# Two adaptive-norm layers: gated linear attention, spatial gating, MLPs, final norm

A Trainium2 kernel in Tile, and a series of changes to it. Each change is traced through the code, then its result is given.

The kernel keeps eight residual tiles `xtiles` of 128 by 1152 in SBUF and works in three token blocks of 384 columns. Weights stream through `w_load` and `w_split`, which turn each into a high and a low part for three-term matmuls; `wpool` and later `rest` hold two split weights each. In the `gla` scope eight heads run through `z_groups`, while the generators `gla_gen` of the two preceding heads advance one `yield` at a time as `cur` and `prev`, and `ada` computes the modulation vectors beside them. Each head leaves a tile `og` in the slots of tag `X`, which `split_og` turns into matmul operands before the residual tiles are loaded back into those slots. The framework orders reads and writes of tiles in code order, and a tile takes its slot at its first write.

## The inputs

The reference program's inputs, by name, type and shape:

~~~text
x_prompt: float32 [1, 128, 1024]
x_sample: float32 [1, 1024, 1024]
state_hgrn: float32 [1, 1, 2, 8, 128, 128]
c: float32 [1, 1024]
c_ctx: float32 [1024]
ada_w: float32 [2, 1024, 6144]
ada_b: float32 [2, 6144]
norm_mix_g: float32 [2, 1024]
norm_mlp_g: float32 [2, 1024]
mlp_w1: float32 [2, 1024, 4096]
mlp_w2: float32 [2, 4096, 1024]
hgrn_w_in: float32 [1, 1024, 5120]
hgrn_lb_logits: float32 [2, 2, 1024]
hgrn_onorm_g: float32 [1, 8, 128]
hgrn_w_out: float32 [1, 1024, 1024]
cm_w_in: float32 [1, 1024, 2048]
cm_ln_g: float32 [1, 1024]
cm_ln_b: float32 [1, 1024]
cm_w_s: float32 [1, 8, 128, 128]
cm_b_s: float32 [1, 8, 128]
cm_w_out: float32 [1, 1024, 1024]
final_norm_g: float32 [1024]
~~~

## The kernel

This version passes the check below. Parts that the changes do not touch are left out, as marked.

~~~python
from contextlib import ExitStack
import concourse.bass as bass
import concourse.tile as tile
from concourse import mybir
from concourse._compat import with_exitstack
F32 = mybir.dt.float32
F32R = mybir.dt.float32r
U8 = mybir.dt.uint8
AF = mybir.ActivationFunctionType
ALU = mybir.AluOpType
PSUM = bass.MemoryType.PSUM
EPS = 1e-6
T = 1152
NC = 9
TB = 384
NTB = 3
KD = 8
V_NORM_MIX = 0
V_NORM_MLP = 16
V_FINAL = 32
V_LN_G = 40
V_LN_B = 48
V_ONORM = 56
V_LOGIT = 64
V_COND = 96
V_ADA_B = 112
V_COLS = 208
def cut(t, off, dims):
    a = t[:]
    return bass.AP(a.tensor, a.offset + off, [list(a.ap[0])] + [list(d) for d in dims])
# ... lines 31 to 55 left out
):
    nc = tc.nc
    const = ctx.enter_context(tc.tile_pool(name="const", bufs=1))
    big = ctx.enter_context(tc.tile_pool(name="big", bufs=1))
    wpool = ctx.enter_context(tc.tile_pool(name="wpool", bufs=2))
    scr = ctx.enter_context(tc.tile_pool(name="scr", bufs=4))
    psum = ctx.enter_context(tc.tile_pool(name="psum", bufs=4, space=PSUM))
    vec_sb = const.tile([128, V_COLS], F32, name="vec_sb")
    nc.sync.dma_start(out=vec_sb, in_=vecs)
    id_sb = const.tile([128, 128], F32, name="id_sb")
    sel_sb = const.tile([128, 6], F32, name="sel_sb")
    pick = const.tile([128, 4], F32R, name="pick")
    mask_sb = const.tile([128, 5, 32], U8, name="mask_sb")
    ones_d = const.tile([128, 128], F32, name="ones_d")
    ones_h = const.tile([128, 128], F32, name="ones_h")
    eps_sb = const.tile([128, 1], F32, name="eps_sb")
    sc32 = const.tile([128, KD, 32], F32, name="sc32")
    sgc = const.tile([128, KD, 2], F32, name="sgc")
    mod = const.tile([128, 2, 48, 2], F32, name="mod")
    amod = const.tile([128, 4, KD, 2], F32, name="amod")
    lb = const.tile([128, 16], F32, name="lb")
    oml = const.tile([128, 16], F32, name="oml")
    lbm = const.tile([128, 16], F32, name="lbm")
# ... lines 79 to 86 left out
    def alloc_x():
        for k in range(KD):
            t = big.tile([128, T], F32, tag="X", name=f"x{k}", bufs=KD)
            xtiles[k] = t
    def ptile(name):
        return big.tile([128, TB], F32R, tag="P", name=name, bufs=48)
    def stile(name, n=TB):
        return scr.tile([128, n], F32, tag="s", name=name)
    def zps(name):
        return psum.tile([128, TB], F32, tag="z", name=name)
    def gps(name):
        return psum.tile([128, TB], F32, tag="g", name=name, bufs=3)
    def ranges(j):
        return [(0, 128, 0), (128, TB, 1)] if j == 0 else [(0, TB, 1)]
    def tbs(j):
        return slice(j * TB, (j + 1) * TB)
    specs = []
# ... lines 104 to 109 left out
    def mlp_specs(l):
        for b in range(8):
            for n in range(4):
                specs.append((w1[l, 4 * b + n], [KD, 128], nc.gpsimd if b == 0 else nc.vector))
            for p in range(4):
                specs.append((w2[l, b, p], [2, 4, 128], nc.gpsimd if b == 7 else nc.vector))
# ... lines 116 to 129 left out
    def w_load():
        i = wstate["load"]
        if i >= len(specs):
            return
        src, shape, _ = specs[i]
        raw = wpool.tile([128] + shape, F32, tag="raw", name="wraw", bufs=2)
        nc.sync.dma_start(out=raw, in_=src)
        raws[i] = raw
        wstate["load"] += 1
    def w_split():
        i = wstate["split"]
        if i >= len(specs):
            return
        if wstate["load"] <= i:
            w_load()
        _, shape, eng = specs[i]
        if wextra:
            wrot[0] = (wrot[0] + 1) % 4
            pool, sfx = (wextra[0], "x") if wrot[0] < 2 else (wpool, "")
        else:
            pool, sfx = wpool, ""
        raw = raws.pop(i)
        hi = pool.tile([128] + shape, F32R, tag="wh" + sfx, name="whi")
        lo = pool.tile([128] + shape, F32R, tag="wl" + sfx, name="wlo")
        nc.scalar.activation(hi, raw, AF.Copy)
        eng.tensor_tensor(out=lo, in0=raw, in1=hi.bitcast(F32), op=ALU.subtract)
        whl[i] = (hi, lo)
        wstate["split"] += 1
        while wstate["load"] < min(len(specs), wstate["split"] + (2 if wextra else 1)):
            w_load()
    def w_next():
        i = wstate["use"]
        wstate["use"] += 1
        while wstate["split"] <= i:
            w_split()
        return whl.pop(i)
    def w_ahead(depth=None):
        d = depth if depth is not None else (3 if wextra else 1)
        n = 0
        while wstate["split"] < wstate["use"] + d and n < 2:
            w_split()
            n += 1
    def mm3(ps, wh, wl, act, n, k0=0, k1=None):
        for k in range(k0, n if k1 is None else k1):
            ah, al = act(k)
            nc.tensor.matmul(ps, wh(k), ah, start=(k == 0), stop=False)
            nc.tensor.matmul(ps, wh(k), al, start=False, stop=False)
            nc.tensor.matmul(ps, wl(k), ah, start=False, stop=(k == n - 1))
    def mm_k(ps, w, act):
        mm3(ps, lambda k: w[0][:, k, :], lambda k: w[1][:, k, :], act, KD)
    def mm_p(ps, w, n2, act):
        mm3(ps, lambda k: w[0][:, n2, k, :], lambda k: w[1][:, n2, k, :], act, 4)
    def split(dst_h, dst_l, src, eng):
        nc.scalar.activation(dst_h, src, AF.Copy)
        eng.tensor_tensor(out=dst_l, in0=src, in1=dst_h.bitcast(F32), op=ALU.subtract)
    ada_pool = [wpool, "raw", 2]
    def ada_load(l, s, k0, per):
        pool, tag, bufs = ada_pool
        raw = pool.tile([128, per, 512], F32, tag=tag, name="adar", bufs=bufs)
        kp, k2 = divmod(k0, 2)
        nc.sync.dma_start(out=raw, in_=ada_w[s, kp, :, k2:k2 + per, :])
        return raw
    def ada_gen(slabs, depth=1, tag="n", per=2):
        todo = [(l, s, k0) for l, s in slabs for k0 in range(0, KD, per)]
        bufs = 1 if tag == "n" else 3
        ahead = [ada_load(*t, per) for t in todo[:depth]]
        ps = None
        for i, (l, s, k0) in enumerate(todo):
            yield
            if k0 == 0:
                ps = psum.tile([128, 512], F32, tag=tag, name="adaps", bufs=bufs)
            raw = ahead.pop(0)
            for k2 in range(per):
                kk = k0 + k2
                g = kk % 4
                nc.tensor.matmul(ps[32 * g:32 * g + 32, :], sc32[:, kk, :], raw[:, k2, :],
                                 start=(kk < 4), stop=(kk >= 4))
            if i + depth < len(todo):
                ahead.append(ada_load(*todo[i + depth], per))
            if k0 + per == KD:
                sbs = []
                for hf in range(2):
                    sb = stile("adas", 256)
                    nc.scalar.activation(sb, ps[:, hf * 256:(hf + 1) * 256], AF.Copy)
                    sbs.append(sb)
                yield
                pt = psum.tile([128, 4, 2], F32, tag=tag, name="adapt", bufs=bufs)
                for q in range(4):
                    nc.tensor.matmul(pt[:, q, :], sbs[q // 2][:, (q % 2) * 128:(q % 2 + 1) * 128], sel_sb[:, 0:2],
                                     start=True, stop=True)
                c0 = V_ADA_B + 48 * l + 4 * s
                nc.vector.tensor_tensor(out=mod[:, l, 4 * s:4 * s + 4, :], in0=pt,
                                        in1=vec_sb[:, c0:c0 + 4].unsqueeze(2).to_broadcast([128, 4, 2]), op=ALU.add)
    def ada_vec(l, s0, per, load, bc_tile, part):
        n = 48 - s0
        todo = [(qt, g) for qt in range(4) for g in range(n // per)]
        ahead = [load(*t) for t in todo[:2 // per or 1]]
        bc = None
        for i, (qt, g) in enumerate(todo):
            if g == 0:
                bc = bc_tile()
                for hf in range(2):
                    row = stile("row", 256)
                    nc.sync.dma_start(out=row, in_=crow[qt, hf].to_broadcast([128, 256]))
                    b = bc[:, hf * 256:(hf + 1) * 256]
                    yield
                    nc.scalar.activation(b, row, AF.Sigmoid)
                    nc.vector.tensor_tensor(out=b, in0=b, in1=row, op=ALU.mult)
            raw = ahead.pop(0)
            for p in range(per):
                if p % 2 == 0:
                    yield
                s = s0 + per * g + p
                for c in range(2):
                    acc = mod[:, l, s, c:c + 1] if qt == 0 else part[:, s - s0, c:c + 1]
                    junk = psum.tile([128, 256], F32, tag="g", name="junk", bufs=3)
                    nc.vector.scalar_tensor_tensor(out=junk, in0=raw[:, p], scalar=1.0,
                                                   in1=bc[:, c * 256:(c + 1) * 256],
                                                   op0=ALU.mult, op1=ALU.mult, accum_out=acc)
            j = i + (2 // per or 1)
            if j < len(todo):
                ahead.append(load(*todo[j]))
            if g == n // per - 1:
                c0 = V_ADA_B + 48 * l + s0
                add = part if qt else vec_sb[:, c0:c0 + n].unsqueeze(2).to_broadcast([128, n, 2])
                nc.vector.tensor_tensor(out=mod[:, l, s0:], in0=mod[:, l, s0:], in1=add, op=ALU.add)
    def ada_vec0():
        def load(qt, g):
            raw = wpool.tile([128, 4, 256], F32, tag="raw", name="adav", bufs=2)
            nc.sync.dma_start(out=raw, in_=ada_w0[qt, g])
            return raw
        def bc_tile():
            return psum.tile([128, 512], F32, tag="n", name="bc", bufs=1)
        return ada_vec(0, 16, 4, load, bc_tile, mod[:, 1, 16:, :])
    def ada_vec1(pool):
        part = pool.tile([128, 48, 2], F32, name="part")
        def load(qt, s):
            raw = pool.tile([128, 1, 256], F32, tag="ada", name="adav", bufs=2)
            nc.sync.dma_start(out=raw, in_=ada_w1[qt, s])
            return raw
        def bc_tile():
            return pool.tile([128, 512], F32, tag="bc", name="bc", bufs=1)
        return ada_vec(1, 0, 1, load, bc_tile, part)
    def make_a(i, k0=0, k1=KD):
        l, sub = divmod(i, 2)
        sc = mod[:, l, 24 * sub + 8 + k0:24 * sub + 8 + k1, :]
        g0 = (V_NORM_MIX if sub == 0 else V_NORM_MLP) + 8 * l
        g = vec_sb[:, g0 + k0:g0 + k1].unsqueeze(2).to_broadcast([128, k1 - k0, 2])
        nc.vector.scalar_tensor_tensor(out=amod[:, i, k0:k1], in0=sc, scalar=1.0, in1=g, op0=ALU.add, op1=ALU.mult)
    accs = {}
    sq_pool = [scr, "s", 4]
    def sq_step(j, k, eng=None):
        xs = xtiles[k][:, tbs(j)]
        if j not in accs:
            acc = scr.tile([128, TB], F32, tag="acc", name="acc", bufs=1)
            nc.scalar.activation(acc, xs, AF.Square)
            accs[j] = acc
        else:
            p, tag, n = sq_pool
            sq = p.tile([128, TB], F32, tag=tag, name="sq", bufs=n)
            nc.scalar.activation(sq, xs, AF.Square)
            (eng or (nc.vector if k == 7 else nc.gpsimd)).tensor_tensor(out=accs[j], in0=accs[j], in1=sq, op=ALU.add)
    rstds = {}
    def rms_fin(j, pool=None):
        ss = psum.tile([128, TB], F32, tag="n", name="ss", bufs=1)
        nc.tensor.matmul(ss, ones_d, accs.pop(j), start=True, stop=True)
        r = (pool or scr).tile([128, TB], F32, tag="rstd", name="rstd", bufs=1)
        nc.scalar.activation(r, ss, AF.Sqrt, bias=eps_sb[:, 0:1])
        nc.vector.reciprocal(r, r)
        rstds[j] = r
    H = {}
    def norm_a(i, j, k):
# ... lines 302 to 305 left out
        t = stile("nt")
        hh = ptile("hh")
        for a, b, c in ranges(j):
            sl = slice(j * TB + a, j * TB + b)
            av = amod[:, i, k, c:c + 1]
            bv = mod[:, l, 24 * sub + k, c:c + 1]
            nc.vector.scalar_tensor_tensor(out=t[:, a:b], in0=xtiles[k][:, sl], scalar=av, in1=r[:, a:b],
                                           op0=ALU.mult, op1=ALU.mult)
            nc.scalar.activation(hh[:, a:b], t[:, a:b], AF.Identity, bias=bv)
        return t, hh
    def norm_b(i, j, k, t, hh):
        l, sub = divmod(i, 2)
        hl = ptile("hl")
        for a, b, c in ranges(j):
            bv = mod[:, l, 24 * sub + k, c:c + 1]
            nc.vector.scalar_tensor_tensor(out=hl[:, a:b], in0=t[:, a:b], scalar=bv,
                                           in1=hh[:, a:b].bitcast(F32), op0=ALU.add, op1=ALU.subtract)
        H[k, j] = (hh, hl)
# ... lines 324 to 336 left out
    def drain(g):
        for _ in g:
            pass
    def step(g):
        next(g, None)
    def hact(j):
        return lambda k: H[k, j]
    def resid(l, m, n, j, ps):
        for a, b, c in ranges(j):
            xs = xtiles[n][:, j * TB + a:j * TB + b]
            g = mod[:, l, 8 * m + n, c:c + 1]
            nc.vector.scalar_tensor_tensor(out=xs, in0=ps[:, a:b], scalar=g, in1=xs, op0=ALU.mult, op1=ALU.add)
    def qstep(queue):
        while queue:
            try:
                next(queue[0])
                return True
            except StopIteration:
                queue.pop(0)
        return False
    def qdrain(queue):
        while qstep(queue):
            pass
    def idle():
        return iter(())
    def first_groups(body, pend):
        ws = [w_next()]
        for j in range(NTB):
            for i in range(3):
                if j == 0 and i > 0:
                    ws.append(w_next())
                if i == 0 and j < 2:
                    while len(pend) > 2 - j:
                        qstep(pend)
                body(i, ws[i], j)
                if j == 2 and i > 0:
                    w_split()
                for _ in range(3):
                    qstep(pend)
                if j == 1 and i == 2:
                    qdrain(pend)
    def tail_groups(bodies, make_norm, per_step, lag, per_w):
        queue = []
        for j in range(NTB):
            for n, body in enumerate(bodies):
                if j and n == lag:
                    queue.append(make_norm(j - 1))
                body(j)
                for _ in range(per_step):
                    qstep(queue)
                if j == 0 and n == 0:
                    w_ahead()
                if j == NTB - 1 and n >= per_w and n % per_w == 0:
                    w_split()
        queue.append(make_norm(NTB - 1))
        return queue
    with tc.manual_schedule():
# ... lines 394 to 407 left out
        for k in range(KD):
            nc.sync.dma_start(out=xtiles[k][:, tbs(0)], in_=xT[k, :, tbs(0)])
        zp0 = {}
        with tc.tile_pool(name="start", bufs=14, reuse_waits="tile") as sp:
            ada_pool[:] = [sp, "ada", 14]
            def steps(g, n):
                for _ in range(n):
                    step(g)
            def loads(j):
                for k in range(KD):
                    nc.sync.dma_start(out=xtiles[k][:, tbs(j)], in_=xT[k, :, tbs(j)])
            def squares(j, eng):
                for k in range(KD):
                    sq_step(j, k, eng)
            ada = ada_gen([(0, 2), (0, 0)], depth=8, tag="g")
            step(ada)
            w_load()
            loads(1)
            ada2 = ada_gen([(0, 3), (0, 1)], depth=8, tag="g")
            step(ada2)
            w_load()
            nc.sync.dma_start(out=id_sb, in_=ident)
            loads(2)
            squares(0, nc.vector)
            rms_fin(0, sp)
            steps(ada, 10)
            make_a(0, 0, 4)
            w_split()
# ... lines 436 to 438 left out
            def z0_half(j, k0, k1):
                if j not in zp0:
                    zp0[j] = zps("zps")
                mm3(zp0[j], lambda k: w0[0][:, k, :], lambda k: w0[1][:, k, :], hact(j), KD, k0, k1)
# ... lines 443 to 456 left out
        def start_norms():
            for _ in range(10):
                yield
            for _ in norm_gen(0, 2):
                yield
            mk = stile("mk", 160)
            nc.sync.dma_start(out=mk, in_=masks)
            nc.vector.tensor_copy(mask_sb.rearrange("p l t -> p (l t)"), mk)
            yield
        pend0 = start_norms()
        OG = {}
        ogt = {}
        with tc.tile_pool(name="gla", bufs=1, reuse_waits="tile") as gla:
            def z_groups(h):
                st = {}
                def silu(dst):
                    def f(j, ps):
                        s = stile("sig")
                        nc.scalar.activation(s, ps, AF.Sigmoid)
                        nc.vector.tensor_tensor(out=dst[:, tbs(j)], in0=ps, in1=s, op=ALU.mult)
                    return f
                def vtok(vt):
                    def f(j, ps):
                        s = stile("vT")
                        nc.scalar.activation(s, ps, AF.Copy)
                        return lambda: vtr(vt, j, s)
                    return f
                def vtr(vt, j, s):
                    tp = gps("vtp")
                    for c in range(3):
                        nc.tensor.transpose(tp[:, c * 128:(c + 1) * 128], s[:, c * 128:(c + 1) * 128], id_sb)
                    nc.scalar.activation(vt[:, 3 * j:3 * j + 3, :], tp.rearrange("p (c v) -> p c v", v=128), AF.Copy)
                def gate(F, d):
                    def f(j, ps):
                        Fs = F[:, d, tbs(j)]
                        nc.scalar.activation(Fs, ps, AF.Sigmoid)
                        nc.gpsimd.tensor_scalar(out=Fs, in0=Fs, scalar1=oml[:, 8 * d + h:8 * d + h + 1],
                                                scalar2=lb[:, 8 * d + h:8 * d + h + 1], op0=ALU.mult, op1=ALU.add)
                    return f
                evs = {}
                def begin(sect):
                    w = w_next()
                    if sect == 4:
                        og = big.tile([128, T], F32, tag="X", name=f"og{h}", bufs=KD)
                        ogt[h] = og
                        st["og"] = og
                        ev = silu(og)
                    elif sect == 3:
                        st["v"] = gla.tile([128, NC, 128], F32, tag="vtok", name="vtok", bufs=2)
                        ev = vtok(st["v"])
                    elif sect == 0:
                        st["q"] = gla.tile([128, T], F32, tag="q", name="q")
                        ev = silu(st["q"])
                    else:
                        if sect == 1:
                            st["F"] = gla.tile([128, 2, T], F32, tag="F", name="F")
                        ev = gate(st["F"], sect - 1)
                    evs[sect] = (w, ev)
                if h == 0:
                    st["v"] = gla.tile([128, NC, 128], F32, tag="vtok", name="vtok", bufs=2)
                    evs[3] = (w0, vtok(st["v"]))
                    seq = [(3, 0), (0, 0), (3, 1), (0, 1), (3, 2), (0, 2)]
                    seq += [(sect, j) for sect in (1, 2, 4) for j in range(NTB)]
                else:
                    seq = [(sect, j) for sect in (4, 3, 0, 1, 2) for j in range(NTB)]
                post = None
                for sect, j in seq:
                    if sect not in evs:
                        begin(sect)
                    w, ev = evs[sect]
                    if h == 0 and sect == 3 and j < 2:
                        ps = zp0[j]
                        if j == 1:
# ... lines 530 to 535 left out
                    post = ev(j, ps)
                    if (j == 0 and h + j + (sect in (1, 2, 4)) > 0) or (h == 0 and sect == 3 and j == 2):
                        w_ahead()
                    yield st
                if post:
                    post()
            order = [(0, 0), (1, 2), (0, 1), (1, 1), (0, 2), (1, 0)]
            def gla_gen(h, st):
                q, F, vt, og = st["q"], st["F"], st["v"], st["og"]
                K = gla.tile([128, 2, T], F32, tag="K", name="K")
                Q = gla.tile([128, 2, T], F32, tag="Q", name="Q")
                A = gla.tile([128, NC, 128], F32, tag="A", name="A")
                A32 = gla.tile([128, NC, 32], F32, tag="A32", name="A32")
                TT = gla.tile([128, T + T // 2], F32, tag="TT", name="TT")
                for j in range(NTB):
                    nc.gpsimd.tensor_scalar(out=K[:, :, tbs(j)], in0=F[:, :, tbs(j)], scalar1=-1.0, scalar2=1.0,
                                            op0=ALU.mult, op1=ALU.add)
                ks = gla.tile([128, T], F32, tag="km", name="ks", bufs=2)
                nc.vector.tensor_tensor(out=ks, in0=K[:, 0, :], in1=K[:, 1, :], op=ALU.add)
                nc.vector.tensor_tensor(out=Q[:, 0, :], in0=q, in1=F[:, 1, :], op=ALU.mult)
                nc.vector.tensor_tensor(out=Q[:, 1, :], in0=q, in1=F[:, 0, :], op=ALU.mult)
                def kmix(hh):
                    return cut(K, 0, [[2 * hh, T // (2 * hh)], [T + hh, 2], [1, hh]])
                def kview(km, hh):
                    return km.rearrange("p (b two i) -> p b two i", two=2, i=hh)
                def blocks(name, lhs, cs, m, rhs):
                    ps = psum.tile([128, len(cs), m], F32, tag="g", name=name, bufs=3)
                    for i, c in enumerate(cs):
                        for b in range(128 // m):
                            t0 = c * 128 + m * b
                            nc.tensor.matmul(ps[m * b:m * b + m, i, :], lhs[:, t0:t0 + m], rhs(c, b),
                                             start=True, stop=True)
                    return ps
                def spread(ps, cs, m):
                    for b in range(128 // m):
                        nc.scalar.activation(A[m * b:m * b + m, cs, m * (b ^ 1):m * (b ^ 1) + m],
                                             ps[m * b:m * b + m], AF.Copy)
                km = gla.tile([128, T], F32, tag="km", name="km", bufs=2)
                nc.scalar.activation(kview(km, 1), kmix(1), AF.Copy)
                yield
                yield
                ps = blocks("aps", ks, range(NC), 32, lambda c, b: q[:, c * 128 + 32 * b:c * 128 + 32 * b + 32])
                nc.scalar.activation(A32, ps, AF.Copy)
                yield
                Tcur, t0c = F, 0
                hh = 1
                for lev in range(7):
                    nb = T // (2 * hh)
                    n = T // hh
                    Tn, t0n = TT, (0 if lev % 2 == 0 else T)
                    if lev < 5:
                        pss = [blocks("lps", km, range(NC), 32, lambda c, b: cut(
                            Q, c * 128 + 32 * b, [[2 * hh, 16 // hh], [T + hh, 2], [1, hh]]))]
                    else:
                        pss = [blocks("lps", km, cs, hh, lambda c, b: Q[:, 1 - b % 2, c * 128 + hh * (b ^ 1):
                                                                        c * 128 + hh * (b ^ 1) + hh])
                               for cs in ([range(NC)] if lev == 5 else [range(5), range(5, NC)])]
                    nc.gpsimd.tensor_tensor(out=cut(Tn, t0n, [[1, n]]), in0=cut(Tcur, t0c, [[2, n]]),
                                            in1=cut(Tcur, t0c + 1, [[2, n]]), op=ALU.mult)
                    nc.vector.tensor_tensor(out=kmix(hh), in0=kview(km, hh),
                                            in1=cut(Tcur, t0c + 1, [[2, nb], [n - 1, 2], [0, hh]]), op=ALU.mult)
                    if lev < 6:
                        km = gla.tile([128, T], F32, tag="km", name="km", bufs=2)
# ... lines 599 to 601 left out
                    nc.vector.tensor_tensor(out=q0, in0=q0, in1=cut(Tcur, t0c + n + 1, [[2, nb], [0, hh]]), op=ALU.mult)
                    nc.vector.tensor_tensor(out=q1, in0=q1, in1=cut(Tcur, t0c, [[2, nb], [0, hh]]), op=ALU.mult)
                    if lev < 5:
                        nc.vector.copy_predicated(A32, mask_sb[:, lev:lev + 1, :].to_broadcast([128, NC, 32]), pss[0])
                    elif lev == 5:
                        spread(pss[0], slice(0, NC), 32)
                        for b in range(4):
                            nc.scalar.activation(A[32 * b:32 * b + 32, :, 32 * b:32 * b + 32],
                                                 A32[32 * b:32 * b + 32], AF.Copy)
                    else:
                        spread(pss[0], slice(0, 5), 64)
                        spread(pss[1], slice(5, NC), 64)
                    Tcur, t0c = Tn, t0n
                    hh *= 2
                    yield
                S = []
                for d in range(2):
                    Sd = gla.tile([128, 8, 128], F32, tag="km", name=f"S{d}", bufs=2)
                    S.append(Sd)
                    nc.sync.dma_start(out=Sd[:, 0 if d == 0 else 7, :], in_=state[d, h])
                for part in range(2):
                    for d, j in order[3 * part:3 * part + 3]:
                        tp = gps("ktp")
                        for c in range(3):
                            t0 = (3 * j + c) * 128
                            nc.tensor.transpose(tp[:, c * 128:(c + 1) * 128], K[:, d, t0:t0 + 128], id_sb)
                        nc.scalar.activation(K[:, d, tbs(j)], tp, AF.Copy)
                    yield
                for part in range(2):
                    for d, j in order[3 * part:3 * part + 3]:
                        ups = gps("ups")
                        cs = [3 * j + c for c in range(3)]
# ... lines 634 to 637 left out
                        for c in cs:
# ... lines 639 to 644 left out
                            i0 = c - 1
                            i1 = i0 + 1 if d == 0 else i0 - 1
                            dc = TT[:, 9 * d + c:9 * d + c + 1]
                            nc.vector.scalar_tensor_tensor(out=S[d][:, i1, :], in0=S[d][:, i0, :], scalar=dc, in1=u,
                                                           op0=ALU.mult, op1=ALU.add)
                    yield
                def o_part(j):
                    ops = gps("ops")
                    for c in range(3):
                        ci = 3 * j + c
                        o = ops[:, c * 128:(c + 1) * 128]
                        tk = slice(ci * 128, (ci + 1) * 128)
                        nc.tensor.matmul(o, vt[:, ci, :], A[:, ci, :], start=True, stop=(ci == 0))
                        if ci > 0:
                            nc.tensor.matmul(o, S[0][:, ci - 1, :], Q[:, 1, tk], start=False, stop=False)
                            nc.tensor.matmul(o, S[1][:, ci - 1, :], Q[:, 0, tk], start=False, stop=True)
                    ogs = og[:, tbs(j)]
                    nc.scalar.activation(cut(TT, j * TB, [[1, TB]]), ops, AF.Square)
                    nc.vector.scalar_tensor_tensor(out=ogs, in0=ops, scalar=vec_sb[:, V_ONORM + h:V_ONORM + h + 1],
                                                   in1=ogs, op0=ALU.mult, op1=ALU.mult)
                o_part(0)
                o_part(1)
                yield
                o_part(2)
                yield
                n4 = T // 4
                ss = psum.tile([128, n4], F32, tag="g", name="oss", bufs=3)
                for b in range(4):
                    nc.tensor.matmul(ss[32 * b:32 * b + 32], ones_h[:, 0:32], cut(TT, b * n4, [[1, n4]]),
                                     start=True, stop=True)
                r = stile("orstd", n4)
                nc.scalar.activation(r, ss, AF.Sqrt, bias=eps_sb[:, 0:1])
                nc.vector.reciprocal(r, r)
                rh = scr.tile([128, n4], F32R, tag="s", name="rh")
                rl = scr.tile([128, n4], F32R, tag="s", name="rl")
                split(rh, rl, r, nc.vector)
                yield
                for b in range(4):
                    rp = psum.tile([128, n4], F32, tag="g", name="orp", bufs=3)
                    lhs = pick[:, b:b + 1].to_broadcast([128, 128])
                    nc.tensor.matmul(rp, lhs, rh, start=True, stop=False)
                    nc.tensor.matmul(rp, lhs, rl, start=False, stop=True)
                    ogs = og[:, b * n4:(b + 1) * n4]
                    nc.vector.tensor_tensor(out=ogs, in0=ogs, in1=rp, op=ALU.mult)
                    if b % 2:
                        yield
            def split_og(h, j):
                oh = ptile("oh")
                ol = ptile("ol")
                split(oh, ol, ogt[h][:, tbs(j)], nc.gpsimd)
                OG[h, j] = (oh, ol)
            def out_group(part, w, np_, n2, j):
                ps = zps("wops")
                mm_p(ps, w, n2, lambda k: OG[4 * part + k, j])
                resid(0, 2, 2 * np_ + n2, j, ps)
            ada = ada_vec0()
            cur = idle()
            prev = idle()
            slot = 0
            for h in range(8):
                for st in z_groups(h):
                    step(prev)
                    step(cur)
                    if h > 0 and slot % 4 != 3:
                        step(ada)
                    if h == 0:
                        for _ in range(5):
                            step(pend0)
                    slot += 1
                drain(prev)
                prev, cur = cur, gla_gen(h, st)
                step(cur)
            drain(ada)
            make_a(1)
            for j in range(NTB):
                for h in range(4):
                    split_og(h, j)
            alloc_x()
            for k in range(4):
                nc.sync.dma_start(out=xtiles[k], in_=xT[k])
            for np_ in range(3):
                w = w_next()
                for n2 in range(2):
                    for j in range(NTB):
                        out_group(0, w, np_, n2, j)
                        if j == 0 and n2 == 0:
                            w_ahead()
                        step(prev)
                        step(cur)
                        if np_ == 1 and n2 == 0:
                            for h in range(4, 7):
                                split_og(h, j)
                            if j == 2:
                                for k in range(4, 7):
                                    nc.sync.dma_start(out=xtiles[k], in_=xT[k])
            drain(prev)
            drain(cur)
            for j in range(NTB):
                split_og(7, j)
            nc.sync.dma_start(out=xtiles[7], in_=xT[7])
        rest = ctx.enter_context(tc.tile_pool(name="rest", bufs=2, reuse_waits="tile"))
        wextra.append(rest)
        sq_pool[:] = [rest, "sq", 3]
        w = w_next()
        for n2 in range(2):
            for j in range(NTB):
                out_group(0, w, 3, n2, j)
                w_ahead()
        ws = {}
        def wo_body(np_, n2):
            def f(j):
                if np_ not in ws:
                    ws[np_] = w_next()
                out_group(1, ws[np_], np_, n2, j)
                sq_step(j, 2 * np_ + n2)
            return f
        pend = tail_groups([wo_body(p, n2) for p in range(4) for n2 in range(2)], lambda j: norm_gen(1, j), 1, 3, 2)
        def mlp(l, pend, make_norm, yp, ada):
            hid = {}
            def a_body(n, w, j):
                ps = zps("aps1")
                mm_k(ps, w, hact(j))
                rl = stile("rl")
                nc.scalar.activation(rl, ps, AF.Relu)
                sq = stile("sqh")
                nc.scalar.activation(sq, rl, AF.Square)
                hh = yp.tile([128, TB], F32R, tag="Y", name="hidh")
                hl = yp.tile([128, TB], F32R, tag="Y", name="hidl")
                split(hh, hl, sq, nc.vector)
                hid[n % 4, j] = (hh, hl)
            def b_body(w, np_, n2, j):
                ps = zps("bps")
                mm_p(ps, w, n2, lambda k: hid[k, j])
                resid(l, 5, 2 * np_ + n2, j, ps)
            step(ada)
            for blk in range(8):
                if blk == 0:
# ... lines 782 to 785 left out
                for n in todo:
                    w = w_next()
                    for j in range(NTB):
                        a_body(n, w, j)
                        if j == 0:
                            w_ahead()
                        step(ada)
                if blk < 7:
                    for np_ in range(4):
                        w = w_next()
                        for n2 in range(2):
                            for j in range(NTB):
                                b_body(w, np_, n2, j)
                                if j == 0 and n2 == 0:
                                    w_ahead()
                                step(ada)
                else:
                    ws = {}
                    def t_body(np_, n2):
                        def f(j):
                            if np_ not in ws:
                                ws[np_] = w_next()
                            b_body(ws[np_], np_, n2, j)
                            sq_step(j, 2 * np_ + n2)
                        return f
# ... lines 811 to 815 left out
        with tc.tile_pool(name="y0", bufs=24, reuse_waits="tile") as yp:
            with tc.tile_pool(name="adap", bufs=1, reuse_waits="tile") as ap:
                pend = mlp(0, pend, lambda j: norm_gen(2, j), yp, ada_vec1(ap))
        def gmlp(gm, pend):
            v = gm.tile([128, NC, 1024], F32, name="v")
# ... lines 821 to 823 left out
            for half in range(2):
                ws = [w_next()]
                for c in range(NC):
                    j, o = divmod(c, 3)
                    ps = psum.tile([128, 512], F32, tag="z", name="vps")
# ... lines 829 to 851 left out
        def ln(gm, v, j):
            mv = gm.tile([128, 3, 2], F32, tag="mv", name="mv", bufs=1)
            for i in range(3):
                bs = gm.tile([128, 2, 6], F32, tag="bs", name="bs", bufs=1)
# ... lines 856 to 858 left out
            rs = gm.tile([128, 3], F32, tag="lnr", name="lnr", bufs=1)
# ... lines 860 to 866 left out
        def s_load(gm, g):
            wsg = gm.tile([128, 128], F32, tag="wsg", name="wsg", bufs=2)
            nc.sync.dma_start(out=wsg, in_=w_s[g])
            bsg = gm.tile([128, 128], F32, tag="bsg", name="bsg", bufs=2)
            nc.sync.dma_start(out=bsg, in_=b_s[g:g + 1, :].to_broadcast([128, 128]))
            sw[g] = (wsg, bsg)
        def gmlp2(gm, v):
            US = {}
            c3 = "p (c t) -> p c t"
            def spatial(g, j, u, wsg, bias):
                sp = gps("sps")
                for c in range(3):
                    nc.tensor.matmul(sp[:, c * 128:(c + 1) * 128], v[:, 3 * j + c, g * 128:(g + 1) * 128], wsg,
                                     start=True, stop=True)
                s = stile("s")
                nc.vector.scalar_tensor_tensor(out=s.rearrange(c3, t=128), in0=sp.rearrange(c3, t=128),
                                               scalar=vec_sb[:, V_LN_G + g:V_LN_G + g + 1],
                                               in1=bias.unsqueeze(1).to_broadcast([128, 3, 128]),
                                               op0=ALU.mult, op1=ALU.add)
                us = v[:, 3 * j:3 * j + 3, g * 128:(g + 1) * 128]
                nc.vector.tensor_tensor(out=us, in0=s.rearrange(c3, t=128), in1=u.rearrange(c3, t=128), op=ALU.mult)
            def us_split(g, j):
                uh = ptile("uh")
                ul = ptile("ul")
                src = v[:, 3 * j:3 * j + 3, g * 128:(g + 1) * 128]
                nc.scalar.activation(uh.rearrange(c3, t=128), src, AF.Copy)
                eng = nc.gpsimd if g % 4 == 3 else nc.vector
                eng.tensor_tensor(out=ul.rearrange(c3, t=128), in0=src, in1=uh.bitcast(F32).rearrange(c3, t=128),
                                  op=ALU.subtract)
                US[g, j] = (uh, ul)
            for g in range(8):
# ... lines 898 to 902 left out
                for j in range(NTB):
# ... lines 904 to 907 left out
                    if j == 0:
                        w_ahead()
                        rps = psum.tile([128, 128], F32, tag="g", name="rowsum", bufs=3)
# ... lines 911 to 917 left out
            def o_body(n, w, j):
                ps = zps("cops")
                mm_k(ps, w, lambda k: US[k, j])
                resid(1, 2, n, j, ps)
# ... lines 922 to 930 left out
            def t_body(i):
                def f(j):
                    if i not in ws:
                        ws[i] = w_next()
                    o_body(4 + i, ws[i], j)
                    if j > 0:
                        sq_step(j, i)
                    sq_step(j, 4 + i)
                return f
            return tail_groups([t_body(i) for i in range(4)], lambda j: norm_gen(3, j), 2, 1, 1)
        lnb = const.tile([128, KD], F32, name="lnb")
        nc.vector.tensor_scalar(out=lnb, in0=vec_sb[:, V_LN_B:V_LN_B + 8], scalar1=128.0, scalar2=None, op0=ALU.mult)
        with tc.tile_pool(name="gm", bufs=1, reuse_waits="tile") as gm:
            v = gmlp(gm, pend)
            pend = gmlp2(gm, v)
        def final_gen(j):
            rms_fin(j)
            yield
            r = rstds.pop(j)
            for k in range(KD):
                y = stile("y")
                nc.vector.scalar_tensor_tensor(out=y, in0=xtiles[k][:, tbs(j)],
                                               scalar=vec_sb[:, V_FINAL + k:V_FINAL + k + 1], in1=r,
                                               op0=ALU.mult, op1=ALU.mult)
                nc.sync.dma_start(out=yT[k, :, tbs(j)], in_=y)
                yield
        with tc.tile_pool(name="y1", bufs=24, reuse_waits="tile") as yp:
# ... lines 958 to 960 left out
    def f(a):
        return np.ascontiguousarray(a)
    def cols(a):
        return a.reshape(-1, 128).T
# ... lines 965 to 998 left out
_OUTS = [("yT", (KD, 128, T)), ("new_state", (2, 8, 128, 128))]
def kernel(**inputs):
# ... lines 1001 to 1005 left out
    args = [nc.dram_tensor(n, a.shape, mybir.dt.from_np(a.dtype), kind="ExternalInput").ap() for n, a in arrays.items()]
    for n, shape in _OUTS:
        args.append(nc.dram_tensor(n, shape, F32, kind="ExternalOutput").ap())
# ... lines 1009 to 1014 left out
~~~

## The check

Each version is built for the chip and then run in the instruction-level simulator with its race detector on. The run must end, and the outputs must be finite and agree with the reference within bounds. A version can fail by a data race (a PSUM bank conflict among them), a semaphore race, a deadlock, NaN or inf, wrong values, a read of memory that it has not written, or a refusal by the build. The simulator fills memory that was never written with NaN and refuses most reads of bytes that still belong to an earlier tile. Tile gives a tile its slot at its first write; tiles of one tag take their slots in the order in which the code first writes them, while other ready work may be reordered; a deadlock over slots is found when the kernel is built.

## Change 1, to the kernel above

~~~diff
--- before.py
+++ after.py
@@ -678,6 +678,7 @@
                 rh = scr.tile([128, n4], F32R, tag="s", name="rh")
                 rl = scr.tile([128, n4], F32R, tag="s", name="rl")
                 split(rh, rl, r, nc.vector)
+                yield
                 yield
                 for b in range(4):
                     rp = psum.tile([128, n4], F32, tag="g", name="orp", bufs=3)
~~~

The change adds one more `yield` in `gla_gen` between the split of `r` into `rh` and `rl` and the loop that uses them. Two things are to be checked: whether the four `scr` slots of tag `s` suffice while `rh` and `rl` stay held over the added step, and whether `og` of each head is fully scaled before `split_og` reads it.

The tiles `r`, `rh` and `rl` use tag `s`, which has four slots. `seq` has 15 entries, so a generator stands at its sixteenth yield after one step at creation and 15 as `cur`. As `prev` it splits in slot 0 of the next head, spends slot 1 on the added yield, and reads `rh` and `rl` in slots 2 and 3. In slots 0 to 2 section 4 writes one `sig` and reads it before yielding; in slot 3 section 3 writes that head's first `vT`. `ada_vec` has one `row` open at a time, and `cur` takes no `s` tile so early. At the split `r`, `rh`, `rl` and a `row` make four; later `rh`, `rl`, a `row` and one `sig` or `vT` make four. The slots suffice.

`drain(prev)` finishes heads 0 to 5 inside the head loop. Heads 4 to 6 are split from the seventh `out_group` iteration on; head 6 needs four calls of `step(prev)` and has had seven. `drain(cur)` stands before `split_og(7, j)`. Each `og` is scaled before it is read.

Verdict: it passes the check.

Result: the version passed the check.

## Change 2, on top of change 1

~~~diff
--- before.py
+++ after.py
@@ -220,7 +220,7 @@
                 c0 = V_ADA_B + 48 * l + 4 * s
                 nc.vector.tensor_tensor(out=mod[:, l, 4 * s:4 * s + 4, :], in0=pt,
                                         in1=vec_sb[:, c0:c0 + 4].unsqueeze(2).to_broadcast([128, 4, 2]), op=ALU.add)
-    def ada_vec(l, s0, per, load, bc_tile, part):
+    def ada_vec(l, s0, per, load, bc_tile, part, junk_tile):
         n = 48 - s0
         todo = [(qt, g) for qt in range(4) for g in range(n // per)]
         ahead = [load(*t) for t in todo[:2 // per or 1]]
@@ -242,8 +242,7 @@
                 s = s0 + per * g + p
                 for c in range(2):
                     acc = mod[:, l, s, c:c + 1] if qt == 0 else part[:, s - s0, c:c + 1]
-                    junk = psum.tile([128, 256], F32, tag="g", name="junk", bufs=3)
-                    nc.vector.scalar_tensor_tensor(out=junk, in0=raw[:, p], scalar=1.0,
+                    nc.vector.scalar_tensor_tensor(out=junk_tile(), in0=raw[:, p], scalar=1.0,
                                                    in1=bc[:, c * 256:(c + 1) * 256],
                                                    op0=ALU.mult, op1=ALU.mult, accum_out=acc)
             j = i + (2 // per or 1)
@@ -253,14 +252,14 @@
                 c0 = V_ADA_B + 48 * l + s0
                 add = part if qt else vec_sb[:, c0:c0 + n].unsqueeze(2).to_broadcast([128, n, 2])
                 nc.vector.tensor_tensor(out=mod[:, l, s0:], in0=mod[:, l, s0:], in1=add, op=ALU.add)
-    def ada_vec0():
+    def ada_vec0(junk_tile):
         def load(qt, g):
             raw = wpool.tile([128, 4, 256], F32, tag="raw", name="adav", bufs=2)
             nc.sync.dma_start(out=raw, in_=ada_w0[qt, g])
             return raw
         def bc_tile():
             return psum.tile([128, 512], F32, tag="n", name="bc", bufs=1)
-        return ada_vec(0, 16, 4, load, bc_tile, mod[:, 1, 16:, :])
+        return ada_vec(0, 16, 4, load, bc_tile, mod[:, 1, 16:, :], junk_tile)
     def ada_vec1(pool):
         part = pool.tile([128, 48, 2], F32, name="part")
         def load(qt, s):
@@ -269,7 +268,9 @@
             return raw
         def bc_tile():
             return pool.tile([128, 512], F32, tag="bc", name="bc", bufs=1)
-        return ada_vec(1, 0, 1, load, bc_tile, part)
+        def junk_tile():
+            return psum.tile([128, 256], F32, tag="g", name="junk", bufs=3)
+        return ada_vec(1, 0, 1, load, bc_tile, part, junk_tile)
     def make_a(i, k0=0, k1=KD):
         l, sub = divmod(i, 2)
         sc = mod[:, l, 24 * sub + 8 + k0:24 * sub + 8 + k1, :]
@@ -384,7 +385,7 @@
                 body(j)
                 for _ in range(per_step):
                     qstep(queue)
-                if j == 0 and n == 0:
+                if j == 0 and n < 2:
                     w_ahead()
                 if j == NTB - 1 and n >= per_w and n % per_w == 0:
                     w_split()
@@ -546,6 +547,7 @@
                 Q = gla.tile([128, 2, T], F32, tag="Q", name="Q")
                 A = gla.tile([128, NC, 128], F32, tag="A", name="A")
                 A32 = gla.tile([128, NC, 32], F32, tag="A32", name="A32")
+                spare[:] = [cut(A, 0, [[1, 256]]), cut(A32, 0, [[1, 256]])]
                 TT = gla.tile([128, T + T // 2], F32, tag="TT", name="TT")
                 for j in range(NTB):
                     nc.gpsimd.tensor_scalar(out=K[:, :, tbs(j)], in0=F[:, :, tbs(j)], scalar1=-1.0, scalar2=1.0,
@@ -692,13 +694,14 @@
             def split_og(h, j):
                 oh = ptile("oh")
                 ol = ptile("ol")
-                split(oh, ol, ogt[h][:, tbs(j)], nc.gpsimd)
+                split(oh, ol, ogt[h][:, tbs(j)], nc.vector if h % 2 else nc.gpsimd)
                 OG[h, j] = (oh, ol)
             def out_group(part, w, np_, n2, j):
                 ps = zps("wops")
                 mm_p(ps, w, n2, lambda k: OG[4 * part + k, j])
                 resid(0, 2, 2 * np_ + n2, j, ps)
-            ada = ada_vec0()
+            spare = []
+            ada = ada_vec0(lambda: spare[0] if slot % 15 < 7 else spare[1])
             cur = idle()
             prev = idle()
             slot = 0
@@ -706,24 +709,26 @@
                 for st in z_groups(h):
                     step(prev)
                     step(cur)
-                    if h > 0 and slot % 4 != 3:
+                    if h > 0 and slot % 15 in (2, 3, 4, 5, 6, 9, 10, 11, 12, 13, 14):
                         step(ada)
                     if h == 0:
                         for _ in range(5):
                             step(pend0)
+                    if h == 7 and slot % 15 > 12:
+                        for hh in range(4):
+                            split_og(hh, slot % 15 - 13)
                     slot += 1
                 drain(prev)
                 prev, cur = cur, gla_gen(h, st)
                 step(cur)
             drain(ada)
             make_a(1)
-            for j in range(NTB):
-                for h in range(4):
-                    split_og(h, j)
+            for h in range(4):
+                split_og(h, 2)
             alloc_x()
             for k in range(4):
                 nc.sync.dma_start(out=xtiles[k], in_=xT[k])
-            for np_ in range(3):
+            for np_ in range(4):
                 w = w_next()
                 for n2 in range(2):
                     for j in range(NTB):
@@ -731,7 +736,8 @@
                         if j == 0 and n2 == 0:
                             w_ahead()
                         step(prev)
-                        step(cur)
+                        if j < 2 or n2 == 0:
+                            step(cur)
                         if np_ == 1 and n2 == 0:
                             for h in range(4, 7):
                                 split_og(h, j)
@@ -745,12 +751,11 @@
             nc.sync.dma_start(out=xtiles[7], in_=xT[7])
         rest = ctx.enter_context(tc.tile_pool(name="rest", bufs=2, reuse_waits="tile"))
         wextra.append(rest)
+        wrot[0] = 3
         sq_pool[:] = [rest, "sq", 3]
-        w = w_next()
-        for n2 in range(2):
-            for j in range(NTB):
-                out_group(0, w, 3, n2, j)
-                w_ahead()
+        for j in range(NTB):
+            out_group(0, w, 3, 1, j)
+            w_ahead()
         ws = {}
         def wo_body(np_, n2):
             def f(j):
~~~

The change sends `ada_vec0` junk to `A` and `A32`, reschedules several steps, runs the `out_group` loop to `np_` 3 inside the `gla` scope, sets `wrot[0]`, and widens early `w_ahead` calls. Two things are to be checked: whether `tail_groups` splits no weight into slots `ws` still needs, and whether `xtiles[7]` receives each `out_group` contribution exactly once, after its load.

In the `wo_body` tail the first weight was split while `wextra` was empty, so it lies in `wpool`. `wrot[0] = 3` sends the next two to `rest` and the third to `wpool`, where `w` is finished by then; this tail fits. In `gmlp2` `per_w` is 1, and at `n` 1 the depth of 3 splits a fifth weight while `ws` keeps four in four slots. That fault lies later in the code.

Tag `X` has eight slots. By `np_` 3, `n2` 1, the loaded `x0` to `x6` hold seven and `og7` holds the eighth. There `resid` makes the first write of `xtiles[7]`, ahead of its load. This Vector instruction waits for `og7`, whose last read is the subtract of `split_og(7, j)`, on `nc.vector` because 7 is odd. That subtract is queued behind it, and the Trainium skill's page on PSUM calls this queue strictly first in, first out. With `resid` stuck, `j` 0 to 2 hold three `z` slots, the repeated call after the scope takes the fourth, and its `j` 1 needs a fifth. Vector and PE both stand still.

Verdict: it deadlocks.

Result: the version deadlocked.

~~~text
DeadlockException: Deadlock detected!
Tile x7_8023 (needed by I-8900, InstTensorScalarPtr from kernel.py::349) is waiting for a slot of tag 'X' of pool 'big' (bufs=8); all of that tag's slots are held by og7_6983, x0_8016, x1_8017, x2_8018, x3_8019, x4_8020, x5_8021, x6_8022.
Tile wops_8984 (needed by I-8985, InstMatmult from kernel.py::175) is waiting for a slot of tag 'z' of pool 'psum' (bufs=4); all of that tag's slots are held by wops_8887, wops_8910, wops_8924, wops_8955.
If the tiles on a line above must be live at the same time, raise bufs= for their tag or give some of them another tag.
  line 1015, in kernel: with tile.TileContext(nc) as tc:
~~~

## Change 3, on top of change 1

~~~diff
--- before.py
+++ after.py
@@ -220,7 +220,7 @@
                 c0 = V_ADA_B + 48 * l + 4 * s
                 nc.vector.tensor_tensor(out=mod[:, l, 4 * s:4 * s + 4, :], in0=pt,
                                         in1=vec_sb[:, c0:c0 + 4].unsqueeze(2).to_broadcast([128, 4, 2]), op=ALU.add)
-    def ada_vec(l, s0, per, load, bc_tile, part):
+    def ada_vec(l, s0, per, load, bc_tile, part, junk_tile):
         n = 48 - s0
         todo = [(qt, g) for qt in range(4) for g in range(n // per)]
         ahead = [load(*t) for t in todo[:2 // per or 1]]
@@ -242,8 +242,7 @@
                 s = s0 + per * g + p
                 for c in range(2):
                     acc = mod[:, l, s, c:c + 1] if qt == 0 else part[:, s - s0, c:c + 1]
-                    junk = psum.tile([128, 256], F32, tag="g", name="junk", bufs=3)
-                    nc.vector.scalar_tensor_tensor(out=junk, in0=raw[:, p], scalar=1.0,
+                    nc.vector.scalar_tensor_tensor(out=junk_tile(), in0=raw[:, p], scalar=1.0,
                                                    in1=bc[:, c * 256:(c + 1) * 256],
                                                    op0=ALU.mult, op1=ALU.mult, accum_out=acc)
             j = i + (2 // per or 1)
@@ -253,14 +252,14 @@
                 c0 = V_ADA_B + 48 * l + s0
                 add = part if qt else vec_sb[:, c0:c0 + n].unsqueeze(2).to_broadcast([128, n, 2])
                 nc.vector.tensor_tensor(out=mod[:, l, s0:], in0=mod[:, l, s0:], in1=add, op=ALU.add)
-    def ada_vec0():
+    def ada_vec0(junk_tile):
         def load(qt, g):
             raw = wpool.tile([128, 4, 256], F32, tag="raw", name="adav", bufs=2)
             nc.sync.dma_start(out=raw, in_=ada_w0[qt, g])
             return raw
         def bc_tile():
             return psum.tile([128, 512], F32, tag="n", name="bc", bufs=1)
-        return ada_vec(0, 16, 4, load, bc_tile, mod[:, 1, 16:, :])
+        return ada_vec(0, 16, 4, load, bc_tile, mod[:, 1, 16:, :], junk_tile)
     def ada_vec1(pool):
         part = pool.tile([128, 48, 2], F32, name="part")
         def load(qt, s):
@@ -269,7 +268,9 @@
             return raw
         def bc_tile():
             return pool.tile([128, 512], F32, tag="bc", name="bc", bufs=1)
-        return ada_vec(1, 0, 1, load, bc_tile, part)
+        def junk_tile():
+            return psum.tile([128, 256], F32, tag="g", name="junk", bufs=3)
+        return ada_vec(1, 0, 1, load, bc_tile, part, junk_tile)
     def make_a(i, k0=0, k1=KD):
         l, sub = divmod(i, 2)
         sc = mod[:, l, 24 * sub + 8 + k0:24 * sub + 8 + k1, :]
@@ -384,7 +385,7 @@
                 body(j)
                 for _ in range(per_step):
                     qstep(queue)
-                if j == 0 and n == 0:
+                if j == 0 and n < per_w:
                     w_ahead()
                 if j == NTB - 1 and n >= per_w and n % per_w == 0:
                     w_split()
@@ -546,6 +547,7 @@
                 Q = gla.tile([128, 2, T], F32, tag="Q", name="Q")
                 A = gla.tile([128, NC, 128], F32, tag="A", name="A")
                 A32 = gla.tile([128, NC, 32], F32, tag="A32", name="A32")
+                spare[:] = [cut(A, 0, [[1, 256]]), cut(A32, 0, [[1, 256]])]
                 TT = gla.tile([128, T + T // 2], F32, tag="TT", name="TT")
                 for j in range(NTB):
                     nc.gpsimd.tensor_scalar(out=K[:, :, tbs(j)], in0=F[:, :, tbs(j)], scalar1=-1.0, scalar2=1.0,
@@ -692,13 +694,14 @@
             def split_og(h, j):
                 oh = ptile("oh")
                 ol = ptile("ol")
-                split(oh, ol, ogt[h][:, tbs(j)], nc.gpsimd)
+                split(oh, ol, ogt[h][:, tbs(j)], nc.vector if h % 2 else nc.gpsimd)
                 OG[h, j] = (oh, ol)
             def out_group(part, w, np_, n2, j):
                 ps = zps("wops")
                 mm_p(ps, w, n2, lambda k: OG[4 * part + k, j])
                 resid(0, 2, 2 * np_ + n2, j, ps)
-            ada = ada_vec0()
+            spare = []
+            ada = ada_vec0(lambda: spare[0] if slot % 15 < 7 else spare[1])
             cur = idle()
             prev = idle()
             slot = 0
@@ -706,32 +709,35 @@
                 for st in z_groups(h):
                     step(prev)
                     step(cur)
-                    if h > 0 and slot % 4 != 3:
+                    if h > 0 and slot % 15 in (2, 3, 4, 5, 6, 9, 10, 11, 12, 13, 14):
                         step(ada)
                     if h == 0:
                         for _ in range(5):
                             step(pend0)
+                    if h == 7 and slot % 15 > 12:
+                        for hh in range(4):
+                            split_og(hh, slot % 15 - 13)
                     slot += 1
                 drain(prev)
                 prev, cur = cur, gla_gen(h, st)
                 step(cur)
             drain(ada)
             make_a(1)
-            for j in range(NTB):
-                for h in range(4):
-                    split_og(h, j)
+            for h in range(4):
+                split_og(h, 2)
             alloc_x()
             for k in range(4):
                 nc.sync.dma_start(out=xtiles[k], in_=xT[k])
-            for np_ in range(3):
+            for np_ in range(4):
                 w = w_next()
-                for n2 in range(2):
+                for n2 in range(2 if np_ < 3 else 1):
                     for j in range(NTB):
                         out_group(0, w, np_, n2, j)
                         if j == 0 and n2 == 0:
                             w_ahead()
                         step(prev)
-                        step(cur)
+                        if j < 2 or n2 == 0 or np_ == 2:
+                            step(cur)
                         if np_ == 1 and n2 == 0:
                             for h in range(4, 7):
                                 split_og(h, j)
@@ -745,12 +751,11 @@
             nc.sync.dma_start(out=xtiles[7], in_=xT[7])
         rest = ctx.enter_context(tc.tile_pool(name="rest", bufs=2, reuse_waits="tile"))
         wextra.append(rest)
+        wrot[0] = 3
         sq_pool[:] = [rest, "sq", 3]
-        w = w_next()
-        for n2 in range(2):
-            for j in range(NTB):
-                out_group(0, w, 3, n2, j)
-                w_ahead()
+        for j in range(NTB):
+            out_group(0, w, 3, 1, j)
+            w_ahead()
         ws = {}
         def wo_body(np_, n2):
             def f(j):
~~~

The change sends `ada_vec0` junk to `A` and `A32`, reschedules several steps, moves half of the last first-part `out_group` work into the `gla` scope, sets `wrot[0]`, and calls `w_ahead` while `n < per_w`. Two things are to be checked: whether junk writes touch `A` and `A32` only while neither holds live values, and whether `w` keeps its slots until its last `out_group`.

During each head h above 0, `spare` names `A` and `A32` of `cur`, which has had one step before slot 0. Slot 1 writes `A32`, slots 2 to 6 run levels 0 to 4, slot 7 runs level 5, which copies `A32` into `A`, and slot 8 runs level 6. `step(ada)` follows `step(cur)` in slots 2 to 6 with `A` and in 9 to 14 with `A32`. Junk thus reaches `A` only before level 5; levels 5 and 6 then write every block of it, the 32-wide diagonal and neighbours and the 64-wide corners. `A32` gets junk only after its last read. `ada_vec0` has 72 yields and gets 77 steps, so `drain(ada)` adds none. Neither tile is live when overwritten.

`w` for `np_` 3 and the weight after it fill both `wpool` slots inside the scope. After `wrot[0] = 3` the `w_ahead` at `j` 0 splits two weights, with `wrot` 0 and 1, into `rest`. The next split goes to `wpool`, at `n` 0 of the tail, after the last `out_group(0, w, 3, 1, j)`. `w` keeps its slots.

Verdict: it passes the check.

Result: the version passed the check.

## Change 4, on top of change 3

~~~diff
--- before.py
+++ after.py
@@ -385,7 +385,7 @@
                 body(j)
                 for _ in range(per_step):
                     qstep(queue)
-                if j == 0 and n < per_w:
+                if j == 0 and n < 2:
                     w_ahead()
                 if j == NTB - 1 and n >= per_w and n % per_w == 0:
                     w_split()
@@ -730,7 +730,7 @@
                 nc.sync.dma_start(out=xtiles[k], in_=xT[k])
             for np_ in range(4):
                 w = w_next()
-                for n2 in range(2 if np_ < 3 else 1):
+                for n2 in range(2):
                     for j in range(NTB):
                         out_group(0, w, np_, n2, j)
                         if j == 0 and n2 == 0:
@@ -751,11 +751,7 @@
             nc.sync.dma_start(out=xtiles[7], in_=xT[7])
         rest = ctx.enter_context(tc.tile_pool(name="rest", bufs=2, reuse_waits="tile"))
         wextra.append(rest)
-        wrot[0] = 3
         sq_pool[:] = [rest, "sq", 3]
-        for j in range(NTB):
-            out_group(0, w, 3, 1, j)
-            w_ahead()
         ws = {}
         def wo_body(np_, n2):
             def f(j):
~~~

The change runs both `n2` halves of `np_` 3 inside the `gla` scope, drops the later `out_group` loop and the `wrot[0]` assignment, and calls `w_ahead` in `tail_groups` while `n < 2`. Two things are to be checked: whether `xtiles[7]` is loaded before `resid` first updates it, and whether every weight held in `ws` keeps its slots until its last matmul.

Tag `X` has eight slots. `x0` to `x3` are loaded before the loop and `x4` to `x6` at `np_ == 1`, `j == 2`; the eighth slot holds `og7`, which `split_og(7, j)` reads after the loop. With both halves of `np_` 3 in the loop, `resid` gets index 7, and its `scalar_tensor_tensor` is the first write of `xtiles[7]`; the load stands after `split_og(7, j)`. The Vector engine waits there for a slot. `og7` is given up only after the subtract of `split_og(7, j)`, which is on `nc.vector` for odd `h` and stands behind the waiting instruction in a first-in, first-out queue. PE then stops in `out_group(1, ...)`, which needs `OG[7, 0]`. The circle is closed. With a free slot `resid` would read unwritten memory, and the load would erase its sum.

As to `ws`, `per_w` is 1 in `gmlp2` and its tail keeps four weights in the two slots each of `wpool` and `rest`. `n < 2` calls `w_ahead` again at `n` 1, and depth 3 splits a fifth. This second fault comes after the `gla` scope, so `xtiles[7]` stops the build first.

Verdict: it deadlocks.

Result: the version deadlocked.

~~~text
DeadlockException: Deadlock detected!
Tile x7_8023 (needed by I-8908, InstTensorScalarPtr from kernel.py::349) is waiting for a slot of tag 'X' of pool 'big' (bufs=8); all of that tag's slots are held by og7_6983, x0_8016, x1_8017, x2_8018, x3_8019, x4_8020, x5_8021, x6_8022.
If the tiles on a line above must be live at the same time, raise bufs= for their tag or give some of them another tag.
  line 1011, in kernel: with tile.TileContext(nc) as tc:
~~~

## Change 5, on top of change 3

~~~diff
--- before.py
+++ after.py
@@ -736,7 +736,7 @@
                         if j == 0 and n2 == 0:
                             w_ahead()
                         step(prev)
-                        if j < 2 or n2 == 0 or np_ == 2:
+                        if j < 2 or n2 == 0:
                             step(cur)
                         if np_ == 1 and n2 == 0:
                             for h in range(4, 7):
~~~

The change drops the `np_ == 2` case from the condition on `step(cur)`, so `cur` advances one step fewer in the `out_group` loop. Two things are to be checked: whether `gla_gen` for head 7 has finished scaling `og` before `split_og(7, j)` reads it, and whether `rh` and `rl` keep their `scr` slots of tag `s` until the `rp` matmuls.

`cur` is `gla_gen` of head 7 and has had one step at creation. The condition now gives `np_` 0, 1 and 2 five steps each and `np_` 3 three, in all 18 against 19 in the version it starts from. The printed yields number 20: three up to `A32`, seven levels, four in the `part` loops, two around `o_part`, two after the split and two in the `rp` loop. After 19 yields only `b` 2 and 3 are left; `drain(cur)` issues them, and `split_og(7, j)` comes after it. The reads of `og` therefore follow all writes of `ogs`.

The split falls in the sixteenth loop step, `np_` 3 with `j` 0; `b` 0 and 1 run at `j` 2 and `b` 2 and 3 in the drain. `r`, `rh` and `rl` take three of the four `s` slots. Meanwhile `out_group` takes `z` slots and `w_split` takes `wpool` slots, `drain(ada)` has ended `ada`, and `prev`, at least 15 steps ahead, is past its end. No other `s` tile appears, and `rh` and `rl` stay until their last `rp` matmul.

Verdict: it passes the check.

Result: the version passed the check.
